# A change to a kernel

A Trainium2 kernel in raw Bass. Each change is traced through the code before it is run; then its result is given, and at the end why.

## The inputs

From the reference program:

~~~python
D_MODEL = 2048
BATCH = 1
SEQ = 512
DEPTH = 2
DEC_BATCH = 8
DEC_SEQ = 4
PAST_LEN = 512
PAGE_SIZE = 128
F32 = jnp.float32
GROUP_W = D_MODEL // 4
RET_HEADS = 4
RET_DV = GROUP_W // RET_HEADS
RET_DK = RET_DV // 2
RET_CHUNK = 128
SB_HEADS = 4
SB_HD = GROUP_W // SB_HEADS
SB_BLOCK = 128
DSA_HEADS = 4
DSA_HD = GROUP_W // DSA_HEADS
IDX_HEADS = 8
IDX_HD = 64
DSA_TOPK_MAX = 256
DSA_BLOCK = 128
DSA_CACHE_W = 2 * DSA_HD + IDX_HD
RW_HD = 64
RW_HEADS = GROUP_W // RW_HD
RW_DECAY_LORA = 96
RW_A_LORA = 96
SHIFT_W = 3 * GROUP_W + RW_DECAY_LORA + RW_A_LORA
RW_LN_EPS = 64e-5
NORM_EPS = 1e-6
ROPE_BASE = 10000.0
IN_COLS = sum(n for _, n in COL_SIZES)
kernel_name = 'hybrid_ret_sb_dsa_rwkv7_step'
_drawn_inputs = setup_inputs
def setup_inputs(seed: int = 0) -> dict:
    key = jax.random.key(seed)
    ks = jax.random.split(key, 24)
    n_pages = PAST_LEN // PAGE_SIZE
    n_used = DEC_BATCH * n_pages
    n_pool = n_used + max(1, n_used // 4)
    nrm = lambda k, s, sc: sc * jax.random.normal(k, s, F32)
    x_prompt = nrm(ks[0], (BATCH, SEQ, D_MODEL), 1.0)
    x_sample = nrm(ks[1], (DEC_BATCH, DEC_SEQ, D_MODEL), 1.0)
    cache_sb_kv = nrm(ks[2], (DEPTH, n_pool, PAGE_SIZE, 2, SB_HEADS, SB_HD), 1.0)
    cache_dsa = nrm(ks[3], (DEPTH, n_pool, PAGE_SIZE, DSA_CACHE_W), 1.0)
    state_ret = nrm(ks[4], (DEPTH, DEC_BATCH, RET_HEADS, RET_DK, RET_DV), 0.5)
    state_wkv = nrm(ks[5], (DEPTH, DEC_BATCH, RW_HEADS, RW_HD, RW_HD), 0.3)
    state_shift = nrm(ks[6], (DEPTH, DEC_BATCH, SHIFT_W), 1.0)
    page_table = jax.random.permutation(ks[7], n_pool)[:n_used].reshape(DEC_BATCH, n_pages).astype(jnp.int32)
    norm_g = 1.0 + nrm(ks[8], (DEPTH, D_MODEL), 0.02)
    w_in = nrm(ks[9], (DEPTH, D_MODEL, IN_COLS), D_MODEL ** -0.5)
    shift_mu = jax.random.uniform(ks[10], (DEPTH, SHIFT_W), F32)
    rw_w0 = jax.random.uniform(ks[11], (DEPTH, GROUP_W), F32, -3.0, 0.0)
    rw_w2 = nrm(ks[12], (DEPTH, RW_DECAY_LORA, GROUP_W), 0.5 * RW_DECAY_LORA ** -0.5)
    rw_a0 = nrm(ks[13], (DEPTH, GROUP_W), 0.1)
    rw_a2 = nrm(ks[14], (DEPTH, RW_A_LORA, GROUP_W), 0.5 * RW_A_LORA ** -0.5)
    rw_kk = 0.85 + nrm(ks[15], (DEPTH, GROUP_W), 0.05)
    rw_ka = 1.0 + nrm(ks[16], (DEPTH, GROUP_W), 0.05)
    rw_rk = nrm(ks[17], (DEPTH, RW_HEADS, RW_HD), 0.1)
    rw_lnx_w = 1.0 + nrm(ks[18], (DEPTH, GROUP_W), 0.02)
    rw_lnx_b = nrm(ks[19], (DEPTH, GROUP_W), 0.01)
    w_out = nrm(ks[20], (DEPTH, D_MODEL, D_MODEL), D_MODEL ** -0.5)
    final_g = 1.0 + nrm(ks[21], (D_MODEL,), 0.02)
    return {'x_prompt': x_prompt, 'x_sample': x_sample, 'cache_sb_kv': cache_sb_kv, 'cache_dsa': cache_dsa,
            'state_ret': state_ret, 'state_wkv': state_wkv, 'state_shift': state_shift, 'page_table': page_table,
            'norm_g': norm_g, 'w_in': w_in, 'shift_mu': shift_mu, 'rw_w0': rw_w0, 'rw_w2': rw_w2,
            'rw_a0': rw_a0, 'rw_a2': rw_a2, 'rw_kk': rw_kk, 'rw_ka': rw_ka, 'rw_rk': rw_rk,
            'rw_lnx_w': rw_lnx_w, 'rw_lnx_b': rw_lnx_b, 'w_out': w_out, 'final_g': final_g}
def setup_inputs(seed=0):
    import zlib
    import numpy as np
    out = dict(_drawn_inputs(seed))
    spreads = {}
    factors = {'rw_kk': 3.144, 'rw_lnx_w': 6.727, 'rw_lnx_b': 24.228, 'final_g': 7.618}
    for name, (base, spread) in spreads.items():
        noise = np.random.default_rng([zlib.crc32(name.encode()), seed]).standard_normal(out[name].shape)
        drawn = base * np.exp(spread * noise) if base else spread * noise
        out[name] = jnp.asarray(drawn.astype(out[name].dtype))
    for name, factor in factors.items():
        out[name] = (out[name] * factor).astype(out[name].dtype)
    return out
~~~

## The kernel

This version passes the check below. Parts that the changes do not touch are left out, as marked.

~~~python
from contextlib import ExitStack, contextmanager
from itertools import chain
import numpy as np
import concourse.bass as bass
from concourse import mybir
F32 = mybir.dt.float32
F32R = mybir.dt.float32r
I32 = mybir.dt.int32
ALU = mybir.AluOpType
ACT = mybir.ActivationFunctionType
AX = mybir.AxisListType
P = 128
D = 2048
KT = D // P
DEPTH = 2
NP = 512
NB = 8
DS = 4
NS = NB * DS
NT = NP + NS
QB = NP // P
TT = QB + 1
# ... lines 23 to 28 left out
LORA = 96
TOPK = 128
TOPK_S = (PAST + DS) // 4
C = 64
# ... lines 33 to 47 left out
ROW_G, ROW_W0, ROW_A0, ROW_KK, ROW_KA, ROW_RK, ROW_LNW, ROW_LNB, ROW_MU = 0, 16, 20, 24, 28, 32, 36, 40, 44
PRM_ROWS = ROW_MU + 14
def constants():
    f = np.float32
    at, parts = {}, []
    def add(name, a):
        a = np.asarray(a, f).reshape(len(a), -1)
        full = np.zeros((P, a.shape[1]), f)
        full[: len(a)] = a
        at[name] = (sum(x.shape[1] for x in parts), a.shape[1])
        parts.append(full)
# ... lines 59 to 92 left out
    row = np.arange(P) % NS
# ... lines 94 to 104 left out
AT, TABLE = constants()
KEPT = AT["chunk_in"][0]
SPREAD = AT["spread"][0]
@contextmanager
def stage(nc, signals):
    with nc.Block() as block:
        yield block
    nc.gpsimd.sem_clear(range(signals[0].num, signals[-1].num + 1))
    nc.all_engine_barrier()
class Steps:
    def __init__(self, engine, sem):
        self.engine, self.sem, self.n = engine, sem, 0
# ... lines 117 to 120 left out
    def wait(self):
        self.engine.wait_ge(self.sem, self.n)
# ... lines 123 to 125 left out
class Loads:
    def __init__(self, engine, sem):
        self.engine, self.sem, self.n = engine, sem, 0
    def __call__(self, out, in_):
        self.n += 16
        self.engine.dma_start(out, in_).then_inc(self.sem, 16)
    def wait(self):
        self.engine.wait_ge(self.sem, self.n)
def inverse_root(act, logged, x, scale=1.0, at=0):
    act.activation(x, x, ACT.Ln, scale=scale).then_inc(logged, 1)
    act.wait_ge(logged, at + 1)
    return act.activation(x, x, ACT.Exp, scale=-0.5)
def inverse_roots(act, scaled, logged, powered, x, scale=1.0):
    for i in range(4):
        act.wait_ge(scaled, 2 * i + 2)
        act.activation(x[:, i, :], x[:, i, :], ACT.Ln, scale=scale).then_inc(logged, 1)
    for i in range(4):
        act.wait_ge(logged, i + 1)
        act.activation(x[:, i, :], x[:, i, :], ACT.Exp, scale=-0.5).then_inc(powered, 1)
class Core:
    def __init__(self, tensors):
        self.consts = tensors["consts"]
        self.x_prompt = tensors["x_prompt"]
        self.x_sample = tensors["x_sample"]
# ... lines 150 to 154 left out
        self.page_table = tensors["page_table"]
        self.norm_g = tensors["norm_g"]
        self.w_in = tensors["w_in"]
        self.shift_mu = tensors["shift_mu"]
        self.rw_w0 = tensors["rw_w0"]
        self.rw_w2 = tensors["rw_w2"]
        self.rw_a0 = tensors["rw_a0"]
        self.rw_a2 = tensors["rw_a2"]
        self.rw_kk = tensors["rw_kk"]
        self.rw_ka = tensors["rw_ka"]
        self.rw_rk = tensors["rw_rk"]
        self.rw_lnx_w = tensors["rw_lnx_w"]
        self.rw_lnx_b = tensors["rw_lnx_b"]
        self.w_out = tensors["w_out"]
        self.final_g = tensors["final_g"]
        self.y_prompt = tensors["y_prompt"]
        self.y_sample = tensors["y_sample"]
# ... lines 172 to 181 left out
def scope(nc, ctx):
    def sb(name, shape, dt=F32):
        return ctx.enter_context(nc.sbuf_tensor(name, shape, dt))
# ... lines 185 to 223 stand in the diff
    return sb(f"{name}_hi", [P, KT, NT], F32R), sb(f"{name}_lo", [P, KT, NT], F32R)
def mix_rows(k):
    return k.mix_spill.rearrange("g p (i t) -> g p i t", t=NT)
RAW, RING, QUARTER = 3, 4, 4
UNITS = 16
class Stream:
    def __init__(self, k, take, w_l, tiles, source, place, due=()):
        self.k, self.w_l, self.tiles, self.place = k, w_l, tiles, place
        self.s_hi, self.s_lo = source
        self.loaded = [next(take) for _ in range(RAW)]
        self.rounded, self.parted, self.used, self.kept_a, self.kept_v = (next(take) for _ in range(5))
        self.shrunk, self.halved, self.opened, self.gated, self.spilled, self.ready = (next(take) for _ in range(6))
        self.x_arrived = [next(take) for _ in range(4)]
        self.pieces = 4 * len(tiles)
# ... lines 238 to 243 left out
        self.squares = None
        self.gate_of = {i: n for n, i in enumerate(i for i, t in enumerate(tiles) if t[2] in ("gate", "silu"))}
        self.spill_after = {i: g for g, i in enumerate(due)}
        count = [0] * RAW
        self.arrived = []
# ... lines 249 to 251 left out
    def tile_kept(self, engine, i):
        engine.wait_ge(self.kept_a, i + 1)
        engine.wait_ge(self.kept_v, i + 1)
    def product(self, i):
        return self.place(i)[:, :, 0:HALF_N]
    def pe(self, pe):
        k = self.k
        for u in range(self.pieces):
# ... lines 260 to 262 left out
            if q == 0 and i >= 2:
                if self.tiles[i - 2][2] != "add":
                    pe.wait_ge(self.kept_a, i - 1)
                pe.wait_ge(self.kept_v, i - 1)
            pe.wait_ge(self.parted, u + 1)
            for t in range(QUARTER):
                f = QUARTER * q + t
                first, last_k = f == 0, f == KT - 1
# ... lines 271 to 278 left out
    def load(self, sp, u):
        i, q = self.order[u]
        col, twice = self.tiles[i][:2]
        part = slice(QUARTER * q, QUARTER * q + QUARTER)
        dst = self.k.raw[:, u % RAW, :, :]
# ... lines 284 to 290 left out
    def load_x(self, sp, i):
        sp.dma_start(self.k.xT[:, i, :], x_rows(self.k)[:, i, :]).then_inc(self.x_arrived[i % 4], 16)
# ... lines 293 to 380 left out
            if i is not None and self.tiles[i][2] == "add":
# ... lines 382 to 393 left out
class Beside:
    def __init__(self, stream, starts):
        self.stream, self.starts = stream, starts
        self.marks = []
    def pe(self, pe, programs):
        units = self.stream.pe(pe)
        given = 0
        for start, program in zip(self.starts, programs):
            before, own = [], []
# ... lines 403 to 416 left out
        for _ in units:
            pass
    def follow(self, engine, programs, until):
        for (before, own), program in zip(self.marks, programs):
# ... lines 421 to 435 left out
def meet(engine, left, n):
    engine.drain().then_inc(left, 1)
    engine.wait_ge(left, 5 * n)
def front(nc, k, l):
    with ExitStack() as ctx:
        sb, ps = scope(nc, ctx)
        weight_buffers(k, "in", sb)
        acc = ps("acc", [P, 2, 2, 512])
        bank = ps("bank", [P, 4, 512])
        slots = lambda region, n: [region[:, NT * i:NT * i + NT] for i in range(n)]
        tiles = []
        for (col, _), out in zip(RET_TILES[0:8], slots(k.R0, 8)):
            tiles.append((col, False, "keep", out))
        for (col, _), out in zip(SB_TILES[0:12], slots(k.R1, 12)):
            tiles.append((col, False, "keep", out))
        for n, (col, _) in enumerate(RET_TILES[8:12]):
            tiles.append((col, False, "gate", k.mix[:, n, :]))
        for (col, width), out in zip(DSA_TILES[0:12], slots(k.R2, 12)):
            tiles.append((col, width == 64, "keep", out))
        for n, (col, _) in enumerate(SB_TILES[12:16]):
            tiles.append((col, False, "gate", k.mix[:, n, :]))
        for (col, _), out in zip(RW_TILES[0:14], slots(k.R0, 14)):
            tiles.append((col, False, "keep", out))
        for n, (col, _) in enumerate(DSA_TILES[12:16]):
            tiles.append((col, False, "gate", k.mix[:, n, :]))
        for (col, _), out in zip(RW_TILES[14:18], slots(k.R0, 18)[14:18]):
            tiles.append((col, False, "silu", out))
        w_l = k.w_in[bass.ds(l, 1)].rearrange("a (k p) c -> p (a k) c", p=P)
        take = iter(k.front)
        stream = Stream(k, take, w_l, tiles, [[h[:, t, :] for t in range(KT)] for h in k.h], lambda i: acc[:, i % 2], due=(23, 39, 57))
        left = next(take)
        first = k.front.index(left) + 1
        mixers = [Retention(k, l, take, stream, bank, left)]
        after = k.front.index(mixers[0].cleared) + 1
# ... lines 470 to 474 left out
        with stage(nc, k.front) as block:
            @block.tensor
            def _(pe):
                beside.pe(pe, [m.pe(pe) for m in mixers])
            @block.scalar
            def _(act):
                head.act(act)
                beside.follow(act, [m.act(act) for m in mixers], stream.act_until)
            @block.vector
            def _(dve):
                head.dve(dve)
                beside.follow(dve, [m.dve(dve) for m in mixers], stream.dve_until)
            @block.gpsimd
            def _(pool):
                beside.follow(pool, [m.pool(pool) for m in mixers], None)
            @block.sync
            def _(sp):
# ... lines 492 to 497 stand in the diff
    k.w_lo = sb(f"{name}_w_lo", [P, RING, QUARTER, P], F32R)
class Squares:
    def __init__(self, k, take, sums):
        self.k, self.sums, self.sq = k, sums, k.scratch
        self.total = k.R0[:, KT * NT:KT * NT + NT]
        self.squared, self.added, self.summed, self.logged = (next(take) for _ in range(4))
    def square(self, act, t):
        if t >= 3:
            act.wait_ge(self.added, t - 2)
        act.activation(self.sq[:, t % 2, :] if t else self.total, self.k.xT[:, t, :], ACT.Square).then_inc(self.squared, 1)
    def add(self, dve, t):
        dve.wait_ge(self.squared, t + 1)
        if t >= 2:
            dve.wait_ge(self.added, t - 1)
        dve.tensor_tensor(self.total, self.total, self.sq[:, t % 2, :], ALU.add).then_inc(self.added, 1)
    def sum(self, pe):
        k, sums = self.k, self.sums
        pe.wait_ge(self.added, KT - 1)
        pe.matmul(sums[:, 0, :], k.c("ones"), self.total[:, 0:NP], start=True, stop=True)
        pe.matmul(sums[:, 1, 0:NS], k.c("ones"), self.total[:, NP:NT], start=True, stop=True).then_inc(self.summed, 1)
    def root(self, act):
        k, sums = self.k, self.sums
        act.wait_ge(self.summed, 1)
        act.activation(k.rs[:, 0:NP], sums[:, 0, :], ACT.Ln, scale=1.0 / D, bias=k.c("eps")).then_inc(self.logged, 1)
        act.activation(k.rs[:, NP:NT], sums[:, 1, 0:NS], ACT.Ln, scale=1.0 / D, bias=k.c("eps")).then_inc(self.logged, 1)
        act.wait_ge(self.logged, 2)
        act.activation(k.rs, k.rs, ACT.Exp, scale=-0.5)
class Normalized:
    def __init__(self, k, l, take, stream, hT):
        self.k, self.l, self.stream, self.hT = k, l, stream, hT
        self.normed, self.rounded, self.prm_arrived = (next(take) for _ in range(3))
    def sp(self, sp):
        k = self.k
        sp.dma_start(k.prm[:, :], k.prm_spill[bass.ds(self.l, 1)].rearrange("a p n -> (a p) n")).then_inc(self.prm_arrived, 16)
        self.stream.sp_until(sp, 0)
    def act(self, act):
# ... lines 534 to 536 left out
        for q in range(4):
            for t in range(4 * q, 4 * q + 4):
                act.wait_ge(self.normed, t + 1)
                act.copy(k.h[0][:, t, :], self.hT[:, t, :]).then_inc(self.rounded, 1)
            if q == 0:
                stream.round_piece(act, 2)
                stream.round_piece(act, 3)
# ... lines 544 to 549 stand in the diff
        for q in range(4):
            for t in range(4 * q, 4 * q + 4):
                dve.scalar_tensor_tensor(self.hT[:, t, :], k.xT[:, t, :], k.prm[:, ROW_G + t:ROW_G + t + 1], k.rs, ALU.mult, ALU.mult).then_inc(self.normed, 1)
# ... lines 553 to 557 left out
                dve.tensor_tensor(k.h[1][:, t, :], self.hT[:, t, :], k.h[0][:, t, :], ALU.subtract).then_inc(stream.ready, 1)
            if q == 1:
# ... lines 560 to 565 stand in the diff
    k.w_lo = sb(f"{name}_w_lo", [P, RING, QUARTER, P], F32R)
class Output:
    def __init__(self, k, l, take, bank):
# ... lines 569 to 576 left out
        tiles = [(P * i, False, "add", k.xT[:, i, :]) for i in range(KT)]
        self.stream = Stream(k, take, w_l, tiles, (self.hi, self.lo), lambda i: bank[:, 2:8:5, :] if i % 2 else bank[:, 0:2, :])
        self.rounded = next(take)
        self.stream.squares = self.squares = Squares(k, take, bank[:, 3:5, :])
    def mixed(self, t):
        return self.k.mix[:, t - 12, :] if t >= 12 else self.k.mix_back[:, t, :]
    def round_mix(self, act, t):
        act.copy(self.hi[t], self.mixed(t)).then_inc(self.rounded, 1)
# ... lines 585 to 587 left out
    def pe(self, units, pe):
        for _ in units:
            pass
        self.squares.sum(pe)
    def act(self, act):
        self.stream.act_at = 3
        self.stream.act_until(act, 4 * self.stream.pieces + 16)
        self.squares.root(act)
    def dve(self, dve):
        self.stream.dve_at = 3
        self.stream.dve_until(dve, 4 * self.stream.pieces + 16)
    def sp(self, sp):
        k, stream = self.k, self.stream
        stream.sp_at = 1
        for i in range(4):
# ... lines 603 to 715 stand in the diff
    def __init__(self, k, l, take, stream, bank, left):
        self.k, self.l, self.stream, self.bank, self.left = k, l, stream, bank, left
        self.swapped, self.sined, self.cosined, self.rotated, self.decayed = (next(take) for _ in range(5))
        self.turned_v, self.turned_k, self.values, self.keys = (next(take) for _ in range(4))
        self.scored, self.masked, self.grown, self.made, self.kept, self.carried = (next(take) for _ in range(6))
        self.loaded, self.stored, self.spread, self.advanced = (next(take) for _ in range(4))
        self.squared, self.summed, self.logged, self.powered, self.cleared = (next(take) for _ in range(5))
        at = 8 * NT
# ... lines 724 to 728 left out
        self.sq = k.R0[:, at:at + 2176].rearrange("p (i t) -> p i t", t=NT)
# ... lines 730 to 735 left out
    def pe(self, pe):
        k, ft, bank = self.k, self.ft, self.bank
# ... lines 738 to 749 left out
        for a in range(TT):
            n, cols = tokens(a)
# ... lines 752 to 764 left out
        def scores(c):
# ... lines 766 to 768 left out
            for h in range(4):
                col = P * (h // 2)
# ... lines 771 to 804 left out
        for h in range(4):
            col = NS * (h // 2)
# ... lines 807 to 843 left out
        k, bank = self.k, self.bank
# ... lines 845 to 877 left out
        k, ft, bank = self.k, self.ft, self.bank
# ... lines 879 to 973 left out
    def sp(self, sp):
        k, l = self.k, self.l
        load, store = Loads(sp, self.loaded), Loads(sp, self.stored)
# ... lines 977 to 992 left out
        self.k, self.l, self.stream, self.bank, self.left = k, l, stream, bank, left
        self.turned_v, self.turned_s, self.rowed_v, self.rowed_s, self.stored = (next(take) for _ in range(5))
        self.scored, self.lowered, self.sized, self.shrunk, self.opened, self.stepped, self.logged = (next(take) for _ in range(7))
        self.weighted, self.summed_up, self.exped, self.own, self.applied, self.kept = (next(take) for _ in range(6))
        self.paged, self.turned, self.copied_v, self.copied_s, self.matched = (next(take) for _ in range(5))
        self.missed, self.summed, self.added, self.left_over, self.consumed = (next(take) for _ in range(5))
        self.loaded = [next(take) for _ in range(RING_P)]
# ... lines 1000 to 1003 left out
        self.pages = k.R0[:, 0:4096].rearrange("p (a x) -> p a x", x=512)
# ... lines 1005 to 1015 left out
        k, ft, bank, kv = self.k, self.ft, self.bank, self.kv
# ... lines 1017 to 1113 left out
        k, bank = self.k, self.bank
# ... lines 1115 to 1177 left out
        k, bank = self.k, self.bank
# ... lines 1179 to 1191 left out
            dve.tensor_tensor(g[:, 0:P], g[:, 0:P], k.c("before"), ALU.mult).then_inc(self.logged, 1)
        def add(h, b):
            u, n, x = QB * h + b, NP - P * b, self.blk(self.logs, h, b)
            dve.wait_ge(self.weighted, u + 1)
            dve.tensor_tensor(x, x, bank[:, 2, 0:n], ALU.add).then_inc(self.summed_up, 1)
# ... lines 1197 to 1251 left out
    def pool(self, pool):
        k = self.k
        pool.sem_clear(range(k.reused[0].num, k.reused[-1].num + 1))
        for h in range(4):
            pool.wait_ge(self.exped, QB * (h + 1))
            for b in range(QB):
                w = self.blk(self.logs, h, b, 0, P)
                last = pool.tensor_tensor(w, w, k.c("before"), ALU.mult)
            last.then_inc(self.own, 1)
        meet(pool, self.left, 2)
        yield
    def sp(self, sp):
        k, l = self.k, self.l
        store = Loads(sp, self.stored)
# ... lines 1266 to 1298 left out
def take_top(dve, step, rounds, top, score, work, first=0):
# ... lines 1300 to 1303 left out
RING_C = 6
class Sparse:
    def __init__(self, k, l, take, stream, bank, left):
        self.k, self.l, self.stream, self.bank, self.left = k, l, stream, bank, left
        self.turned_in, self.rowed_v, self.rowed_s, self.weighed, self.stored, self.wv_stored, self.wv_loaded = (next(take) for _ in range(7))
        self.multiplied, self.rectified, self.added, self.looked, self.biased, self.exped, self.normed = (next(take) for _ in range(7))
        self.turned, self.copied, self.applied, self.kept, self.own, self.arranged, self.wx_loaded = (next(take) for _ in range(7))
# ... lines 1311 to 1313 left out
        self.loaded = [next(take) for _ in range(RING_C)]
        self.cleared = next(take)
# ... lines 1316 to 1327 left out
        self.pages = k.R1[:, 3976:3976 + 384 * RING_C].rearrange("p (x c) -> p x c", c=384)
# ... lines 1329 to 1340 left out
        k, ft, bank, tm = self.k, self.ft, self.bank, self.tm
# ... lines 1342 to 1428 left out
        for _ in range(16):
# ... lines 1430 to 1449 left out
        k, ft, bank = self.k, self.ft, self.bank
# ... lines 1451 to 1507 left out
        act.activation(self.logit, self.logit, ACT.Exp, bias=self.small[:, 0, 0:1], accum_out=self.small[:, 0, 1:2]).then_inc(self.exped, 1)
# ... lines 1509 to 1513 left out
        k, ft, bank, tm, score, work = self.k, self.ft, self.bank, self.tm, self.score, self.work
# ... lines 1515 to 1526 left out
        def add(q, h):
            u, w = 8 * q + h, P * (q + 1)
            s, g = score[:, 0:w], tm[:, q, 320 + h:321 + h]
            dve.wait_ge(self.rectified, u + 1)
            if h == 0:
                last = dve.tensor_scalar(s, self.rel[:, u % 2, 0:w], g, None, ALU.mult)
            else:
                last = dve.scalar_tensor_tensor(s, self.rel[:, u % 2, 0:w], g, s, ALU.mult, ALU.add)
            last.then_inc(self.added, 1)
            dve.wait_ge(self.added, u + 1)
# ... lines 1537 to 1638 left out
        store, valued = Loads(sp, self.stored), Loads(sp, self.valued)
# ... lines 1640 to 1646 left out
        load = Loads(sp, self.wv_loaded)
# ... lines 1648 to 1693 left out
        self.k, self.l, self.stream, self.bank, self.left = k, l, stream, bank, left
        self.loaded, self.lora_loaded, self.stored, self.turned, self.rowed_a, self.rowed_v, self.headed = (next(take) for _ in range(7))
        self.differed, self.shifted, self.negated, self.doubled, self.opened, self.logged, self.halved = (next(take) for _ in range(7))
# ... lines 1697 to 1936 left out
    def pool(self, pool):
        meet(pool, self.left, 4)
        yield
# ... lines 1940 to 1961 left out
PAIRS = NC // 2
# ... lines 1963 to 1966 left out
class DeltaRule:
# ... lines 1968 to 2196 left out
    def act(self, act):
# ... lines 2198 to 2201 left out
        def copy(g, name, n, out=None):
            act.wait_ge(made[name], g + 1)
            act.copy(self.of(out or name, g), self.plane(n)).then_inc(kept[name], 1)
# ... lines 2205 to 2236 left out
        def square(o):
            y, sq, *_ = self.norm_parts(o)
            act.wait_ge(kept["centered"], o + 1)
            if o >= 1:
                act.wait_ge(kept["stepped_o"], o)
            act.activation(sq, y, ACT.Square).then_inc(kept["squared"], 1)
        def root(o):
            *_, sums = self.norm_parts(o)
            sq = self.norm_parts(o)[1]
            act.wait_ge(made["spread"], o + 1)
            act.activation(sq, sums, ACT.Ln, scale=1.0 / C, bias=k.c("ln_eps")).then_inc(kept["logged"], 1)
            act.wait_ge(kept["logged"], o + 1)
            act.activation(sq, sq, ACT.Exp, scale=-0.5).then_inc(kept["rooted"], 1)
# ... lines 2250 to 2292 left out
    def dve(self, dve):
# ... lines 2294 to 2298 left out
        def add(g, name, n, out, other):
            dve.wait_ge(made[name], g + 1)
            dve.tensor_tensor(self.of(out, g), self.plane(n), self.of(other, g), ALU.add).then_inc(kept[name], 1)
# ... lines 2302 to 2349 left out
        def finish(o):
            y, sq, gains, offsets, out, _ = self.norm_parts(o)
# ... lines 2352 to 2401 left out
    def pool(self, pool):
        kept = self.kept
        eye = self.mask("eye64")
        def unit(g):
            pool.wait_ge(kept["n"], g + 1)
            pool.tensor_tensor(self.of("d", g), self.of("n", g), eye, ALU.add).then_inc(kept["d1"], 1)
        unit(0)
        for g in range(1, PAIRS):
            unit(g)
        yield
    def sp(self, sp):
        k, l, samples = self.k, self.l, self.samples
        load, back, store = Loads(sp, self.loaded), Loads(sp, self.returned), Loads(sp, self.stored)
# ... lines 2415 to 2443 left out
class Samples:
    def __init__(self, k, l, sb, tmp):
        self.k, self.l, self.tmp = k, l, tmp
        self.vec = sb("rs_vec", [P, DS, 6, C])
        self.state = sb("rs_state", [P, HALF, C])
        self.mine = sb("rs_mine", [P, DS, HALF])
        self.other = sb("rs_other", [P, DS, HALF])
        self.sa = sb("rs_sa", [P, HALF])
        self.y = sb("rs_y", [P, DS, HALF])
    def load(self, load):
        for s in range(NB):
            for half in range(2):
                load(self.vec[16 * s + half:16 * s + 16:2], self.k.sample_rows.rearrange("(s t) (v h d) -> s h t v d", t=DS, v=6, h=H8)[s])
# ... lines 2457 to 2477 left out
def rwkv(nc, k, l):
    with ExitStack() as ctx:
        sb, ps = scope(nc, ctx)
# ... lines 2481 to 2483 left out
            def _(pe):
                for _ in rule.pe(pe):
                    pass
            @block.scalar
            def _(act):
                for _ in rule.act(act):
                    pass
            @block.vector
            def _(dve):
                for _ in rule.dve(dve):
                    pass
            @block.gpsimd
            def _(pool):
                for _ in rule.pool(pool):
                    pass
            @block.sync
            def _(sp):
                for _ in rule.sp(sp):
                    pass
# ... lines 2503 to 2505 left out
OUTPUTS = [("y_prompt", (1, NP, D)), ("y_sample", (NB, DS, D)),
           ("p_sb", (DEPTH, 1, NP, 2, 4, P)), ("p_dsa", (DEPTH, 1, NP, DSA_W)), ("p_ret", (DEPTH, 1, 4, 64, P)),
           ("p_wkv", (DEPTH, 1, H8, 64, 64)), ("p_shift", (DEPTH, 1, SHIFT_W)),
           ("s_sb", (DEPTH, NB, DS, 2, 4, P)), ("s_dsa", (DEPTH, NB, DS, DSA_W)), ("s_ret", (DEPTH, NB, 4, 64, P)),
           ("s_wkv", (DEPTH, NB, H8, 64, 64)), ("s_shift", (DEPTH, NB, SHIFT_W))]
FRONT_SIGNALS = 140
MIX_BACK = 203232
BOTH_AT = 84864
OUT_AT = BOTH_AT + 4 * 24 * NT
def build(nc, tensors):
# ... lines 2516 to 2522 stand in the diff
        k.prm = sb("prm", [P, PRM_ROWS])
        k.pages = sb("pages", [1, NB * PAGES], I32)
        k.scratch = sb("scratch", [P, 2, NT])
        k.mix = sb("mix", [P, 4, NT])
        k.R0 = sb("region_0", [P, R0_SIZE])
        k.xT = k.R0[:, 0:KT * NT].rearrange("p (i t) -> p i t", t=NT)
        k.rs = k.R0[:, R0_SIZE - NT:R0_SIZE]
        k.ft = k.R0[:, 0:SLOTS * NT].rearrange("p (s t) -> p s t", t=NT)
        k.prm_spill = nc.dram_tensor("prm_spill", (DEPTH, P, PRM_ROWS), F32, kind="Internal").ap()
# ... lines 2532 to 2534 left out
        k.out_tiles = nc.alloc_sbuf_tensor_at("out_tiles", [P, 12, NT], F32R, offset=OUT_AT + 8 * RING * QUARTER * P)
        k.mix_spill = nc.dram_tensor("mix_spill", (3, P, 4 * NT), F32, kind="Internal").ap()
        k.x_spill = nc.dram_tensor("x_spill", (P, KT * NT), F32, kind="Internal").ap()
# ... lines 2538 to 2564 stand in the diff
                k.both = scope(nc, layer)[0]("regions_1_2", [P, 2 * R1_SIZE])
                k.R1, k.R2 = k.both[:, 0:R1_SIZE], k.both[:, R1_SIZE:2 * R1_SIZE]
                place_d(k)
                with ExitStack() as most:
                    k.h = split_pair(scope(nc, most)[0], "h")
                    front(nc, k, l)
                rwkv(nc, k, l)
        store_y(nc, k)
def kernel(**inputs):
# ... lines 2574 to 2580 left out
    for name, a in arrays.items():
        tensors[name[3:]] = nc.dram_tensor(name, a.shape, mybir.dt.from_np(a.dtype), kind="ExternalInput").ap()
    for name, shape in OUTPUTS:
        tensors[name] = nc.dram_tensor("out_" + name, shape, F32, kind="ExternalOutput").ap()
# ... lines 2585 to 2587 left out
~~~

## The check

Each version is built for the chip and then run in the instruction-level simulator with its race detector on. The run must end, and the outputs must be finite and agree with the reference within bounds. A version can fail by a data race, a semaphore race, a deadlock, NaN or inf, wrong values, a read of memory that it has not written, or a refusal by the build. The simulator fills memory that was never written with NaN and refuses most reads of bytes that still belong to an earlier tile.

## Change 1, to the kernel above

~~~diff
--- before.py
+++ after.py
@@ -185,39 +185,6 @@
     def ps(name, shape):
         return ctx.enter_context(nc.psum_tensor(name, shape, F32))
     return sb, ps
-def turn(nc, k, name, jobs):
-    turned, kept_v, kept_s = k.signals[:3]
-    R = 4
-    with ExitStack() as ctx:
-        _, ps = scope(nc, ctx)
-        banks = ps(f"{name}_banks", [P, R, 512])
-        with stage(nc, k.signals) as block:
-            @block.tensor
-            def _(pe):
-                for n, (pieces, _) in enumerate(jobs):
-                    if n >= R:
-                        before = n - R
-                        pe.wait_ge(kept_v if before % 2 == 0 else kept_s, before // 2 + 1)
-                    at = 0
-                    for piece in pieces:
-                        rows, cols = piece.shape
-                        last = pe.transpose(banks[0:cols, n % R, at:at + rows], piece, k.c("ident")[0:rows, 0:rows])
-                        at += rows
-                    last.then_inc(turned, 1)
-            def copies(engine, copy, kept, odd):
-                for n, (_, outs) in enumerate(jobs):
-                    if n % 2 != odd:
-                        continue
-                    engine.wait_ge(turned, n + 1)
-                    for m, (view, dst) in enumerate(outs):
-                        last = copy(dst, view(banks[:, n % R, :]))
-                    last.then_inc(kept, 1)
-            @block.vector
-            def _(dve):
-                copies(dve, dve.tensor_copy, kept_v, 0)
-            @block.scalar
-            def _(act):
-                copies(act, act.copy, kept_s, 1)
 HALF_N = NT // 2
 R0_SIZE, R1_SIZE = 10368, 12 * NT
 def split_pair(sb, name):
@@ -492,6 +459,7 @@
                 head.sp(sp)
                 beside.follow(sp, [m.sp(sp) for m in mixers], stream.sp_until)
                 sp.wait_ge(stream.spilled, 16 * 3)
+                sp.wait_ge(k.x_spilled, 16)
 def weight_buffers(k, name, sb):
     k.raw = sb(f"{name}_w_raw", [P, RAW, QUARTER, P])
     k.w_hi = sb(f"{name}_w_hi", [P, RING, QUARTER, P], F32R)
@@ -544,6 +512,7 @@
                 stream.act_at = 1
             elif q < 3:
                 stream.act_until(act, 8 * q)
+        act.wait_ge(k.x_spilled, 16)
     def dve(self, dve):
         k, stream = self.k, self.stream
         dve.wait_ge(self.prm_arrived, 16)
@@ -560,6 +529,7 @@
                 stream.dve_at = 1
             if 1 <= q < 3:
                 stream.dve_until(dve, 8 * q)
+        dve.wait_ge(k.x_spilled, 16)
 def weight_buffers(k, name, sb):
     k.raw = sb(f"{name}_w_raw", [P, RAW, QUARTER, P])
     k.w_hi = sb(f"{name}_w_hi", [P, RING, QUARTER, P], F32R)
@@ -603,113 +573,261 @@
             stream.load_x(sp, i)
         stream.sp_until(sp, 4 * stream.pieces + 16)
         sp.wait_ge(stream.spilled, 16 * KT)
-def turn_x(nc, k, rows):
-    jobs = []
-    for a in range(TT):
-        n = P if a < QB else NS
-        for q in range(4):
-            jobs.append(([rows[0:n, a, P * (4 * q + i):P * (4 * q + i + 1)] for i in range(4)],
-                         [(lambda b, n=n: b[:, 0:4 * n].rearrange("p (i t) -> p i t", t=n), k.xT[:, 4 * q:4 * q + 4, a * P:a * P + n])]))
-    turn(nc, k, "xin", jobs)
-def norm(nc, k, name, gains, out):
-    with stage(nc, k.signals) as block:
-        @block.vector
-        def _(dve):
-            for t in range(KT):
-                dve.scalar_tensor_tensor(out[:, t, :], k.xT[:, t, :], gains[:, t:t + 1], k.rs, ALU.mult, ALU.mult)
-def load_parameters(nc, k):
-    with ExitStack() as ctx:
-        sb, _ = scope(nc, ctx)
-        rows = sb("prm_rows", [DEPTH * PRM_ROWS, P])
-        columns = sb("prm_columns", [P, DEPTH * PRM_ROWS])
-        loaded, cleared, stored = k.signals[:3]
-        with stage(nc, k.signals) as block:
+def x_rows(k):
+    return k.x_spill.rearrange("p (k t) -> p k t", t=NT)
+def tokens(a):
+    return (P, slice(a * P, a * P + P)) if a < QB else (NS, slice(NP, NT))
+class Parameters:
+    def __init__(self, k, take, sb, bank):
+        self.k, self.bank = k, bank
+        self.rows = sb("prm_rows", [DEPTH * PRM_ROWS, P])
+        self.columns = sb("prm_columns", [P, DEPTH * PRM_ROWS])
+        self.cleared, self.loaded, self.turned, self.kept, self.stored = (next(take) for _ in range(5))
+        self.loads = DEPTH * 12
+    def sp(self, sp):
+        k, rows = self.k, self.rows
+        sp.wait_ge(self.cleared, 1)
+        load = Loads(sp, self.loaded)
+        for l in range(DEPTH):
+            def full(row, ap, n):
+                row += PRM_ROWS * l
+                load(rows[row:row + n, :], ap[l:l + 1].rearrange("a (n p) -> (a n) p", p=P))
+            full(ROW_G, k.norm_g, KT)
+            for row, ap in ((ROW_W0, k.rw_w0), (ROW_A0, k.rw_a0), (ROW_KK, k.rw_kk), (ROW_KA, k.rw_ka),
+                            (ROW_LNW, k.rw_lnx_w), (ROW_LNB, k.rw_lnx_b)):
+                full(row, ap, 4)
+            rk = PRM_ROWS * l + ROW_RK
+            load(rows[rk:rk + 4, :], k.rw_rk[l:l + 1].rearrange("a (j h) d -> (a j) (h d)", h=2))
+            mu, at = k.shift_mu[l:l + 1], PRM_ROWS * l + ROW_MU
+            for first, col, n in ((0, 0, 4), (5, 608, 8)):
+                load(rows[at + first:at + first + n, :], mu[:, col:col + P * n].rearrange("a (n p) -> (a n) p", p=P))
+            for slot, col in ((4, 512), (13, 1632)):
+                load(rows[at + slot:at + slot + 1, 0:LORA], mu[:, col:col + LORA])
+        sp.wait_ge(self.kept, 1)
+        store = Loads(sp, self.stored)
+        for l in range(DEPTH):
+            store(k.prm_spill[l], self.columns[:, PRM_ROWS * l:PRM_ROWS * l + PRM_ROWS])
+        store.wait()
+    def pe(self, pe):
+        n = DEPTH * PRM_ROWS
+        pe.wait_ge(self.loaded, 16 * self.loads)
+        pe.transpose(self.bank[:, 0:n], self.rows[:, :], self.k.c("ident")[0:n, 0:n]).then_inc(self.turned, 1)
+    def dve(self, dve):
+        dve.wait_ge(self.turned, 1)
+        dve.tensor_copy(self.columns[:, :], self.bank[:, 0:DEPTH * PRM_ROWS]).then_inc(self.kept, 1)
+TURNS = 4 * TT
+BANKS = 4
+def job(n):
+    a, q = divmod(n, 4)
+    rows, cols = tokens(a)
+    return a, q, rows, cols
+class Beginning:
+    PARAMETERS_AT = 12
+    def __init__(self, k, take, sb, ps):
+        self.k = k
+        self.rows = sb("x_in_rows", [P, TT, D])
+        self.total = sb("x_total", [P, 2, 512])
+        self.sq = sb("x_squares", [P, 2, 512])
+        self.banks = ps("xin_banks", [P, BANKS, 512])
+        self.sums = ps("first_sums", [P, 2, 512])
+        self.eyes, self.table, self.turned, self.kept, self.squared, self.added, self.summed, self.logged = (next(take) for _ in range(8))
+        self.x_came = [next(take) for _ in range(TT)]
+    def load_x(self, act):
+        k = self.k
+        for a in range(TT):
+            n, _ = tokens(a)
+            rows = k.x_prompt[0, P * a:P * a + P, :] if a < QB else k.x_sample.rearrange("b t d -> (b t) d")
+            act.dma_start(self.rows[0:n, a, :], rows).then_inc(self.x_came[a], 16)
+        act.dma_start(k.table[:, 2 * P:KEPT], k.consts[:, 2 * P:KEPT]).then_inc(self.table, 16)
+    def place(self, a, q):
+        return self.total[:, a % 2, :] if q == 0 else self.sq[:, q % 2, :]
+    def pe(self, pe, parameters):
+        k = self.k
+        pe.wait_ge(self.eyes, 16)
+        for n in range(TURNS):
+            a, q, rows, cols = job(n)
+            if q == 0:
+                pe.wait_ge(self.x_came[a], 16)
+            if n >= BANKS:
+                pe.wait_ge(self.kept, n - BANKS + 1)
+                pe.wait_ge(self.squared, n - BANKS + 1)
+            for i in range(4):
+                t = 4 * q + i
+                last = pe.transpose(self.banks[:, n % BANKS, rows * i:rows * i + rows], self.rows[0:rows, a, P * t:P * t + P], k.c("ident")[0:rows, 0:rows])
+            last.then_inc(self.turned, 1)
+            if n == self.PARAMETERS_AT:
+                parameters.pe(pe)
+            if q == 1 and a >= 1:
+                self.sum(pe, a - 1)
+        self.sum(pe, TT - 1)
+    def sum(self, pe, a):
+        n, _ = tokens(a)
+        out = self.sums[:, 0, P * a:P * a + P] if a < QB else self.sums[:, 1, 0:NS]
+        pe.wait_ge(self.added, 3 * a + 3)
+        for i in range(4):
+            last = pe.matmul(out, self.k.c("ones"), self.total[:, a % 2, n * i:n * i + n], start=(i == 0), stop=(i == 3))
+        last.then_inc(self.summed, 1)
+    def dve(self, dve, parameters):
+        for n in range(TURNS):
+            a, q, rows, cols = job(n)
+            dve.wait_ge(self.turned, n + 1)
+            dve.tensor_copy(self.k.xT[:, 4 * q:4 * q + 4, cols], self.banks[:, n % BANKS, 0:4 * rows].rearrange("p (i t) -> p i t", t=rows)).then_inc(self.kept, 1)
+            if n == self.PARAMETERS_AT + 1:
+                parameters.dve(dve)
+    def act(self, act):
+        k, sums = self.k, self.sums
+        for n in range(TURNS):
+            a, q, rows, cols = job(n)
+            act.wait_ge(self.turned, n + 1)
+            if q == 0 and a >= 2:
+                act.wait_ge(self.summed, a - 1)
+            if q == 3:
+                act.wait_ge(self.added, 3 * a + 1)
+            elif q >= 1 and a >= 1:
+                act.wait_ge(self.added, 3 * a)
+            act.activation(self.place(a, q)[:, 0:4 * rows], self.banks[:, n % BANKS, 0:4 * rows], ACT.Square).then_inc(self.squared, 1)
+        act.wait_ge(self.kept, TURNS)
+        act.dma_start(x_rows(k), k.xT[:, :, :]).then_inc(k.x_spilled, 16)
+        act.wait_ge(self.table, 16)
+        act.wait_ge(self.summed, TT)
+        act.activation(k.rs[:, 0:NP], sums[:, 0, :], ACT.Ln, scale=1.0 / D, bias=k.c("eps")).then_inc(self.logged, 1)
+        act.activation(k.rs[:, NP:NT], sums[:, 1, 0:NS], ACT.Ln, scale=1.0 / D, bias=k.c("eps")).then_inc(self.logged, 1)
+        act.wait_ge(self.logged, 2)
+        act.activation(k.rs, k.rs, ACT.Exp, scale=-0.5)
+    def pool(self, pool):
+        added = 0
+        for n in range(TURNS):
+            a, q, rows, cols = job(n)
+            if q == 0:
+                continue
+            total = self.total[:, a % 2, 0:4 * rows]
+            pool.wait_ge(self.squared, n + 1)
+            if q >= 2:
+                pool.wait_ge(self.added, added)
+            pool.tensor_tensor(total, total, self.place(a, q)[:, 0:4 * rows], ALU.add).then_inc(self.added, 1)
+            added += 1
+def begin(nc, k):
+    with ExitStack() as own:
+        sb, ps = scope(nc, own)
+        take = iter(k.front)
+        x = Beginning(k, take, sb, ps)
+        parameters = Parameters(k, take, sb, ps("prm_bank", [P, 512]))
+        pages = next(take)
+        with stage(nc, k.front) as block:
+            @block.sync
+            def _(sp):
+                sp.dma_start(k.table[:, 0:2 * P], k.consts[:, 0:2 * P]).then_inc(x.eyes, 16)
+                sp.dma_start(k.pages[:, :], k.page_table.rearrange("a b -> (a b)").unsqueeze(0)).then_inc(pages, 16)
+                parameters.sp(sp)
+                sp.wait_ge(pages, 16)
+            @block.scalar
+            def _(act):
+                x.load_x(act)
+                x.act(act)
+            @block.tensor
+            def _(pe):
+                x.pe(pe, parameters)
             @block.vector
             def _(dve):
-                dve.memset(rows[:, :], 0.0).then_inc(cleared, 1)
+                dve.memset(parameters.rows[:, :], 0.0).then_inc(parameters.cleared, 1)
+                x.dve(dve, parameters)
+            @block.gpsimd
+            def _(pool):
+                x.pool(pool)
+class Ending:
+    def __init__(self, k, take, sb, ps):
+        self.k = k
+        self.gains = sb("gain_rows", [P, D])
+        self.y = sb("y", [P, TT, D])
+        self.rs = sb("token_roots", [P, TT])
+        self.banks = ps("yout_banks", [P, BANKS, 512])
+        self.root_bank = ps("root_bank", [P, 512])
+        self.gains_came, self.roots_turned, self.roots_kept, self.turned, self.kept_v, self.scaled, self.gained, self.stored = (next(take) for _ in range(8))
+        self.by_v = [n % 5 in (0, 2, 4) for n in range(TURNS)]
+    def count(self, by_v, n):
+        return sum(v == by_v for v in self.by_v[0:n])
+    def out(self, n):
+        a, q, rows, _ = job(n)
+        return self.y[0:rows, a, 512 * q:512 * q + 512]
+    def gain(self, n):
+        _, q, rows, _ = job(n)
+        return self.gains[0:rows, 512 * q:512 * q + 512]
+    def sp(self, sp):
+        k = self.k
+        sp.dma_start(self.gains[:, :], k.final_g.unsqueeze(0).to_broadcast([P, D])).then_inc(self.gains_came, 16)
+        store = Loads(sp, self.stored)
+        for a in range(TT):
+            n, _ = tokens(a)
+            sp.wait_ge(self.kept_v, self.count(True, 4 * a + 4))
+            sp.wait_ge(self.gained, self.count(False, 4 * a + 4))
+            rows = k.y_prompt[0, P * a:P * a + P, :] if a < QB else k.y_sample.rearrange("b t d -> (b t) d")
+            store(rows, self.y[0:n, a, :])
+        store.wait()
+        sp.wait_ge(self.gains_came, 16)
+    def pe(self, pe):
+        k = self.k
+        for a in range(TT):
+            rows, cols = tokens(a)
+            last = pe.transpose(self.root_bank[0:rows, 16 * a:16 * a + 16], k.rs[0:16, cols], k.c("ident")[0:16, 0:16])
+        last.then_inc(self.roots_turned, 1)
+        for n in range(TURNS):
+            a, q, rows, cols = job(n)
+            if n >= BANKS:
+                before = n - BANKS
+                if self.by_v[before]:
+                    pe.wait_ge(self.kept_v, self.count(True, before + 1))
+                else:
+                    pe.wait_ge(self.scaled, self.count(False, before + 1))
+            for i in range(4):
+                last = pe.transpose(self.banks[0:rows, n % BANKS, P * i:P * i + P], k.xT[:, 4 * q + i, cols], k.c("ident"))
+            last.then_inc(self.turned, 1)
+    def dve(self, dve):
+        roots = self.root_bank[:, 0:16 * TT].rearrange("p (a r) -> p a r", r=16)
+        dve.wait_ge(self.roots_turned, 1)
+        dve.tensor_copy(self.rs[:, 0:QB], roots[:, 0:QB, 0]).then_inc(self.roots_kept, 1)
+        dve.tensor_copy(self.rs[0:NS, QB:TT], roots[0:NS, QB:TT, 0]).then_inc(self.roots_kept, 1)
+        dve.wait_ge(self.roots_kept, 2)
+        dve.wait_ge(self.gains_came, 16)
+        for n in range(TURNS):
+            if self.by_v[n]:
+                a, _, rows, _ = job(n)
+                dve.wait_ge(self.turned, n + 1)
+                dve.scalar_tensor_tensor(self.out(n), self.banks[0:rows, n % BANKS, :], self.rs[0:rows, a:a + 1], self.gain(n), ALU.mult, ALU.mult).then_inc(self.kept_v, 1)
+    def act(self, act):
+        act.wait_ge(self.roots_kept, 2)
+        for n in range(TURNS):
+            if not self.by_v[n]:
+                a, _, rows, _ = job(n)
+                act.wait_ge(self.turned, n + 1)
+                act.activation(self.out(n), self.banks[0:rows, n % BANKS, :], ACT.Copy, scale=self.rs[0:rows, a:a + 1]).then_inc(self.scaled, 1)
+    def pool(self, pool):
+        pool.wait_ge(self.gains_came, 16)
+        done = 0
+        for n in range(TURNS):
+            if not self.by_v[n]:
+                done += 1
+                pool.wait_ge(self.scaled, done)
+                pool.tensor_tensor(self.out(n), self.out(n), self.gain(n), ALU.mult).then_inc(self.gained, 1)
+def store_y(nc, k):
+    with ExitStack() as ctx:
+        sb, ps = scope(nc, ctx)
+        end = Ending(k, iter(k.front), sb, ps)
+        with stage(nc, [k.x_spilled] + k.front) as block:
             @block.sync
             def _(sp):
-                sp.wait_ge(cleared, 1)
-                load = Loads(sp, loaded)
-                for l in range(DEPTH):
-                    def full(row, ap, n):
-                        row += PRM_ROWS * l
-                        load(rows[row:row + n, :], ap[l:l + 1].rearrange("a (n p) -> (a n) p", p=P))
-                    full(ROW_G, k.norm_g, KT)
-                    for row, ap in ((ROW_W0, k.rw_w0), (ROW_A0, k.rw_a0), (ROW_KK, k.rw_kk), (ROW_KA, k.rw_ka),
-                                    (ROW_LNW, k.rw_lnx_w), (ROW_LNB, k.rw_lnx_b)):
-                        full(row, ap, 4)
-                    rk = PRM_ROWS * l + ROW_RK
-                    load(rows[rk:rk + 4, :], k.rw_rk[l:l + 1].rearrange("a (j h) d -> (a j) (h d)", h=2))
-                    mu, at = k.shift_mu[l:l + 1], PRM_ROWS * l + ROW_MU
-                    for first, col, n in ((0, 0, 4), (5, 608, 8)):
-                        load(rows[at + first:at + first + n, :], mu[:, col:col + P * n].rearrange("a (n p) -> (a n) p", p=P))
-                    for slot, col in ((4, 512), (13, 1632)):
-                        load(rows[at + slot:at + slot + 1, 0:LORA], mu[:, col:col + LORA])
-                load.wait()
-        turn(nc, k, "prm", [([rows[:, :]], [(lambda b: b[:, 0:DEPTH * PRM_ROWS], columns[:, :])])])
-        with stage(nc, k.signals) as block:
-            @block.sync
-            def _(sp):
-                store = Loads(sp, stored)
-                for l in range(DEPTH):
-                    store(k.prm_spill[l], columns[:, PRM_ROWS * l:PRM_ROWS * l + PRM_ROWS])
-                store.wait()
-def x_rows(k):
-    return k.x_spill.rearrange("p (k t) -> p k t", t=NT)
-def store_x(nc, k):
-    stored, *rest = k.signals
-    with ExitStack() as ctx:
-        _, ps = scope(nc, ctx)
-        squares = Squares(k, iter(rest), ps("first_sums", [P, 2, 512]))
-        with stage(nc, k.signals) as block:
-            @block.sync
-            def _(sp):
-                store = Loads(sp, stored)
-                store(x_rows(k), k.xT[:, :, :])
-                store.wait()
+                end.sp(sp)
             @block.scalar
             def _(act):
-                for t in range(KT):
-                    squares.square(act, t)
-                squares.root(act)
+                end.act(act)
             @block.tensor
             def _(pe):
-                squares.sum(pe)
+                end.pe(pe)
             @block.vector
             def _(dve):
-                for t in range(1, KT):
-                    squares.add(dve, t)
-def store_y(nc, k):
-    with ExitStack() as ctx:
-        sb, _ = scope(nc, ctx)
-        rows = sb("fg_rows", [KT, P])
-        fg = sb("fg", [P, KT])
-        yT = sb("yT", [P, KT, NT])
-        y = sb("y", [P, TT, D])
-        moved, = k.signals[:1]
-        with stage(nc, k.signals) as block:
-            @block.sync
-            def _(sp):
-                sp.dma_start(rows[:, :], k.final_g.rearrange("(n p) -> n p", p=P)).then_inc(moved, 16)
-                sp.wait_ge(moved, 16)
-        turn(nc, k, "fgt", [([rows[:, :]], [(lambda b: b[:, 0:KT], fg[:, :])])])
-        norm(nc, k, "final", fg, yT)
-        jobs = []
-        for a in range(TT):
-            n = P if a < QB else NS
-            for q in range(4):
-                jobs.append(([yT[:, 4 * q + i, a * P:a * P + n] for i in range(4)], [(lambda b, n=n: b[0:n, :], y[0:n, a, 512 * q:512 * q + 512])]))
-        turn(nc, k, "yout", jobs)
-        with stage(nc, k.signals) as block:
-            @block.sync
-            def _(sp):
-                store = Loads(sp, moved)
-                store(k.y_prompt.rearrange("b (a p) d -> p (b a) d", p=P), y[:, 0:QB, :])
-                store(k.y_sample.rearrange("b t d -> (b t) d"), y[0:NS, QB, :])
-                store.wait()
-def tokens(a):
-    return (P, slice(a * P, a * P + P)) if a < QB else (NS, slice(NP, NT))
+                end.dve(dve)
+            @block.gpsimd
+            def _(pool):
+                end.pool(pool)
 def side_by_side(n, width):
     return lambda b: b[:, 0:width * n].rearrange("p (i t) -> p i t", t=n)
 class Retention:
@@ -2516,7 +2634,7 @@
     k = Core(tensors)
     with ExitStack() as ctx, nc.allow_non_contiguous_dma(reason="rows of a few values"):
         sb, _ = scope(nc, ctx)
-        k.signals = [ctx.enter_context(nc.semaphore(f"signal_{i}")) for i in range(16)]
+        k.x_spilled = ctx.enter_context(nc.semaphore("x_spilled"))
         k.front = [ctx.enter_context(nc.semaphore(f"front_{i}")) for i in range(FRONT_SIGNALS)]
         k.table = sb("table", [P, KEPT])
         k.c = lambda name: k.table[:, AT[name][0]:AT[name][0] + AT[name][1]]
@@ -2538,27 +2656,8 @@
         k.sample_rows = nc.dram_tensor("sample_rows", (NS, 6 * GW), F32, kind="Internal").ap()
         k.sample_y = nc.dram_tensor("sample_y", (NS, GW), F32, kind="Internal").ap()
         k.sample_w = nc.dram_tensor("sample_w", (NS, 8), F32, kind="Internal").ap()
-        arrived, arrived_x = k.signals[:2]
-        with ExitStack() as own:
-            sb2, _ = scope(nc, own)
-            rows = sb2("x_in_rows", [P, TT, D])
-            with stage(nc, k.signals) as block:
-                @block.sync
-                def _(sp):
-                    load = Loads(sp, arrived)
-                    load(k.table[:, :], k.consts[:, 0:KEPT])
-                    load(k.pages[:, :], k.page_table.rearrange("a b -> (a b)").unsqueeze(0))
-                    load.wait()
-                @block.scalar
-                def _(act):
-                    load = Loads(act, arrived_x)
-                    load(rows[:, 0:QB, :], k.x_prompt.rearrange("b (a p) d -> p (b a) d", p=P))
-                    load(rows[0:NS, QB, :], k.x_sample.rearrange("b t d -> (b t) d"))
-                    load.wait()
-            turn_x(nc, k, rows)
-            store_x(nc, k)
-        load_parameters(nc, k)
         nc.scalar.preload_act_table_set("natural_log_exp_and_others")
+        begin(nc, k)
         with nc.Fori(0, DEPTH) as l:
             nc.scalar.preload_act_table_set("natural_log_exp_and_others")
             with ExitStack() as layer:
~~~

### Trace

1. Hunks in order.
 - `turn` is removed, with its three `k.signals`.
 - `front`'s sync block gains `sp.wait_ge(k.x_spilled, 16)`. `Normalized.act` and `Normalized.dve` each gain the same wait at their end.
 - `turn_x`, `norm`, `load_parameters` and `store_x` are removed. `x_rows` and `tokens` move up.
 - `Parameters` is new: `prm_rows`, `prm_columns`, one PSUM bank, five semaphores.
 - `Beginning` is new: `x_in_rows`, `x_total`, `x_squares`, six banks, 8 + 5 semaphores. `begin` joins the two.
 - `Ending` and a new `store_y`: `gain_rows`, `y`, `token_roots`, five banks, eight semaphores.
 - `build` swaps `k.signals` (16) for `k.x_spilled`, drops the old opening stages and calls `begin`.

2. Space. PSUM in `begin` is 4 + 2 + 1 = 7 banks, and in `store_y` 4 + 1 = 5, both within 8. SBUF in `begin` per partition is 40960 (rows) + 4096 + 4096 + 512 + 464 = 50128 bytes. `BOTH_AT` + 50128 = 134992, below `OUT_AT` = 84864 + 52224 = 137088, if the lasting tensors end by `BOTH_AT`. `store_y` takes 8192 + 40960 + 20 bytes, less than the old `yT` + `y`. Semaphores: `begin` takes 8 + 5 + 5 + 1 = 19 of 140.

3. Who fills the table? Sync loads columns 0:256 under `eyes`, and PE waits for `eyes` at 16. ACT loads 256:KEPT and waits for `table` before `k.c("eps")`. The transposes need `ident` and `sum` needs `ones`. The `add` calls that place them are left out, so their being the first two tables is not visible. The name `eyes` and the split at `2 * P` are consistent with it, nothing more.

4. PE loop. n=0: waits `x_came[0]`, writes bank 0. n=4: waits `kept` and `squared` ≥ 1, the two readers of bank 0. n=19: both ≥ 16, so n=15 is freed from bank 3. Sample jobs have rows=32 and write columns 32i to 32i+32 on 128 partitions with a 32 by 32 identity; the shapes fit.

5. Can `sum` deadlock? `sum(0)` comes after n=5 and waits for `added` ≥ 3, which needs squares 0 to 3. The square of n=3 waits for `added` ≥ 1, produced from n=1. ACT at n=8 waits for `summed` ≥ 1, already issued behind n=5. `sum(3)` follows n=17 and waits for 12; ACT at n=16 waits for `summed` ≥ 3, given behind n=13. `sum(4)` waits for 15, the last count from GpSimd. The circle never shuts.

6. Are the square buffers reused early? q=1 and q=3 use `sq[1]`, q=2 uses `sq[0]`. q=3 waits for 3a+1, after the q=1 add. q=1 of the next token block waits for 3a, after all earlier adds. `total[a % 2]` is overwritten only after `summed` ≥ a-1, which is the sum of block a-2. GpSimd adds in place, waits for its own `added` when q ≥ 2, and for q=1 starts on ACT's data covered by `squared` ≥ n+1. Each reuse has its own wait.

7. `sums` bank 0 gets four groups at disjoint columns, one after another. Each `start` clears bits, not data, and every earlier group is already complete, so nothing later accumulates onto them. The ACT reads wait for `summed` ≥ 5.

8. Do ACT and DVE meet in a bank? Both wait for `turned` ≥ n+1, then `tensor_copy` and `ACT.Square` read `banks[:, n % BANKS, ...]`. Nothing orders them. The Trainium skill's PSUM page counts two engines reading one bank and quadrant together as a collision on silicon. Both are reads, so no bytes depend on the order. Whether the simulator's detector reports read against read is not settled by the printed lines. This stays open as the largest risk.

9. Parameters. Loads per layer are 1 + 6 + 1 + 2 + 2 = 12, so 24 in all, and PE waits for 384. The DVE memset precedes them through `cleared`. PE serves them after n=12; DVE waits after its copy n=13, while PE needs `kept` ≥ 10 and `squared` ≥ 10 for n=13. `kept` here is `Parameters`' own semaphore, and sync stores only after it. `store.wait()` stays, and the waits on `loaded`, `turned` and `kept` replace the stage boundaries between load, turn and store.

10. The x spill. ACT waits for `kept` ≥ 20, then starts the DMA from `xT` on `x_spilled`, and the stage ends without waiting for it. Can layer 0 overwrite `xT` first? `Normalized` only reads `xT`. Kept tiles and mixer data go into R0 afterwards, and both ACT and DVE wait for `x_spilled` at the end of the head. The head's `act_until(act, 8 * q)` and `dve_until` are called with at most 16; tile 0 cannot be complete before all 16 `ready` parts exist, so a keep there would stall rather than overwrite. The body is left out. Mixer work on other engines is marked behind tiles. The later read of `x_spill` by `load_x` is behind sync's wait in `front`.

11. Is `x_spilled` cleared badly? It is allocated directly before `k.front`; stages over `k.front` start above it. It stays at 16, so the second trip passes at once, with its data already landed. `store_y` clears `[k.x_spilled] + k.front` after its block. Printed lines hold no other `k.signals` use; the stage line of `rwkv` is left out.

12. `k.rs`: the Ln writes go to R0[9824:10368], clear of `xT` at 0:8704 which the DMA reads. The Exp waits for `logged` ≥ 2. The function set is loaded before `begin`.

13. `Ending`. `k.rs[0:16, cols]` transposes to `[rows, 16]`, five groups making 80 columns. Column 0 of each is the root per token. DVE waits for `roots_kept` ≥ 2 before using it as a scalar, and ACT does too. Banks have one reader each: n=0, 2, 4 DVE; n=1, 3 ACT. PE at n=4 waits for `kept_v` ≥ 1, at n=5 for `scaled` ≥ 1, at n=19 (before=15, DVE) for `kept_v` ≥ 10. The DVE jobs in 0 to 15 are 0, 2, 4, 5, 7, 9, 10, 12, 14, 15, ten in all. Correct.

14. GpSimd multiplies only SBUF data after `scaled` and `gains_came`. The store for a=0 needs `kept_v` ≥ 2 and `gained` ≥ 2; jobs 0, 2 and 1, 3 match. For a=4 it is 12 and 8. The product x·root·gain keeps the old value up to rounding.

15. Weighing. Counts, slots and spill ordering all close. The riskiest access is the simultaneous ACT and DVE read of one `xin_banks` bank; its reuse closes with the waits on `kept` and `squared`, but the readers themselves stay unordered. It would surface as a bank conflict if read pairs are reported. The table order in step 3 is a lesser risk. The expectation is a pass, with a bank conflict as the main alternative.

Verdict before the run: it passes the check (chance of passing: 69 in 100).

### Result

The version failed with a data race.

~~~text
PsumBankConflict: PSUM bank conflict (core 0): Activation READ(xin_banks) and the earlier DVE READ(xin_banks) both use PSUM bank 0, partitions 0-31, and nothing orders them: the earlier instruction is DVE instruction #2 and engine Activation is only synchronized with DVE instructions through #0.
Prior Instruction I-312 : DVE TensorCopy wait:S[front_2]>=1 out=[dt.float32@region_0_set:[[10368, 128], [544, 4], [1, 128]]] in=[dt.float32@xin_banks_set:[[2048, 128], [1, 512]]]  update:S[front_3]++1
Current Instruction I-98 : ACT Activation wait:S[front_2]>=1 out=[dt.float32@x_total_set:[[1024, 128], [1, 512]]] in=[dt.float32@xin_banks_set:[[2048, 128], [1, 512]], 0, 1, 0] func=ActivationFunctionType.Square  update:S[front_4]++1
~~~

## Trying a fix

Step 8 found it: `tensor_copy` (I-312) and the ACT `Square` (I-98) both read `xin_banks` bank 0 after `front_2`, `turned`, reaches 1. Ordering is needed for every job; making ACT wait for `kept`, `front_3`, supplies it. `Ending` gives each bank one reader.

~~~diff
--- before.py
+++ after.py
@@ -679,5 +679,5 @@
         for n in range(TURNS):
             a, q, rows, cols = job(n)
-            act.wait_ge(self.turned, n + 1)
+            act.wait_ge(self.kept, n + 1)
             if q == 0 and a >= 2:
                 act.wait_ge(self.summed, a - 1)
~~~

DVE copies job n before raising `kept` to n+1, and that copy itself follows `turned`, so ACT's read comes after both. DVE waits only for PE and the parameter turn, never for ACT directly; PE needs just earlier `kept` and `squared` counts, so no circle forms. No space or semaphore is added. The remaining risk is a later fault in the x spill across the stage or in the left-out table order. Chance of passing: 82 in 100.

The patched version passed the check.

The pass confirms that one wait for DVE's count orders the pair in every job; the patched version was not run on a chip. It cures the fault and gives up the overlap of a job's two reads. DVE waiting for `squared` instead is untested. Two corrections: "PE needs just earlier `kept` and `squared` counts" omits `eyes`, `x_came`, `loaded` and `added`, though no circle follows, since `sum` asks only for jobs that PE has already turned; "`Ending` gives each bank one reader" holds per job: bank 0 goes from DVE to ACT at n=8.

## Why change 1 failed

The deciding rule is in the Trainium skill's PSUM page: two different engines on one bank and quadrant at once collide, two reads included. A chip could be harmed too: colliding readers gave status 1004 and mostly wrong data; how far these two would overlap is not run. Before the change, `turn` gave each job to one engine by parity, and `Squares.square` read `k.xT` in SBUF.

The trace in hindsight. Step 8 found the exact pair and then misjudged it. It wrote "Both are reads, so no bytes depend on the order" and called the detector's view "not settled by the printed lines".

The first claim contradicts the page that the step cites, where colliding readers mostly receive wrong data. The second is true of the printed check, which does not name a bank conflict; the page's rule made a report the likelier outcome, and the run settled it. Step 15 still ranked this below a pass.

Step 10 says that a keep "would stall rather than overwrite". That rests on `Stream` bodies that are left out, so it is unproved, although no fault appeared there. Step 15's "Counts, slots and spill ordering all close" is too strong for the same reason, and step 2 leaves the slots conditional on where the lasting tensors end.

Step 13's "Banks have one reader each" is true of a job and false of a bank: bank 0 of `yout_banks` is read by DVE at n=4 and by ACT at n=8. PE's wait for `kept_v` before it writes n=8, and ACT's wait for `turned` after it, order those two reads. In step 9 two semaphores bear the name `kept`: the count of 10 is `Beginning`'s, and the one that sync waits for is `Parameters`'.

The counts in steps 2, 4, 5, 9, 13 and 14 hold when recomputed: 50128 bytes, 384 for the loads, and 12 and 8 for the last store. The patched version passed, so no second fault showed behind the first.

To carry over. When a change gives a PSUM bank a second reader on another engine, look for a chain of waits that puts one read after the other, either directly or through a third engine. When both read the same job, a shared wait on the producer, or PE waiting for both before reuse, does not order them, and two unordered reads of one bank and quadrant count as a conflict.
